# A change to a kernel

A Trainium2 kernel in raw Bass. Each change is traced through the code before it is run; then its result is given, and at the end why.

## The inputs

From the reference program:

~~~python
D_MODEL = 2048
BATCH = 1
SEQ = 512
DEPTH = 2
N_EVEN = (DEPTH + 1) // 2
N_ODD = DEPTH // 2
W_A = D_MODEL // 2
W_B = D_MODEL // 2
HEAD_DIM = 64
CONV_A = 3
CONV_B = 31
W_C = D_MODEL
POOL_WINDOWS = (2, 4, 8, 16)
N_POOL_GROUPS = len(POOL_WINDOWS)
G_C = W_C // N_POOL_GROUPS
EVEN_IN = 4 * W_A + 3 * W_B
ODD_IN = 2 * W_C
EPS = 1e-6
kernel_name = "hybrid_shortconv_conformer_pool_sandwich"
_drawn_inputs = setup_inputs
def setup_inputs(seed: int = 0) -> dict:
    key = jax.random.key(seed)
    ks = jax.random.split(key, 24)
    f32 = jnp.float32
    def nrm(k, shape, scale):
        return jax.random.normal(k, shape, f32) * scale
    def gain(k, shape):
        return 1.0 + 0.05 * jax.random.normal(k, shape, f32)
    return {
        "x": jax.random.normal(ks[0], (BATCH, SEQ, D_MODEL), f32),
        "e_norm_pre": gain(ks[1], (N_EVEN, D_MODEL)),
        "e_norm_post": gain(ks[2], (N_EVEN, D_MODEL)),
        "e_w_in": nrm(ks[3], (N_EVEN, D_MODEL, EVEN_IN), D_MODEL ** -0.5),
        "e_a_conv": nrm(ks[4], (N_EVEN, CONV_A, W_A), CONV_A ** -0.5),
        "e_b_conv": nrm(ks[5], (N_EVEN, CONV_B, W_B), CONV_B ** -0.5),
        "e_b_conv_bias": nrm(ks[6], (N_EVEN, W_B), 0.02),
        "e_b_ln_g": gain(ks[7], (N_EVEN, W_B)),
        "e_b_ln_b": nrm(ks[8], (N_EVEN, W_B), 0.02),
        "e_w_out": nrm(ks[9], (N_EVEN, W_A + W_B, D_MODEL), (W_A + W_B) ** -0.5),
        "o_norm_pre": gain(ks[10], (N_ODD, D_MODEL)),
        "o_norm_post": gain(ks[11], (N_ODD, D_MODEL)),
        "o_w_in": nrm(ks[12], (N_ODD, D_MODEL, ODD_IN), D_MODEL ** -0.5),
        "o_c_w": nrm(ks[13], (N_ODD, N_POOL_GROUPS, G_C, G_C), G_C ** -0.5),
        "o_c_b": nrm(ks[14], (N_ODD, N_POOL_GROUPS, G_C), 0.02),
        "o_c_scale": gain(ks[15], (N_ODD, W_C)),
        "o_w_out": nrm(ks[16], (N_ODD, W_C, D_MODEL), W_C ** -0.5),
    }
def setup_inputs(seed=0):
    import zlib
    import numpy as np
    out = dict(_drawn_inputs(seed))
    spreads = {}
    factors = {'e_b_conv_bias': 3.101, 'e_b_ln_b': 6.75}
    for name, (base, spread) in spreads.items():
        noise = np.random.default_rng([zlib.crc32(name.encode()), seed]).standard_normal(out[name].shape)
        drawn = base * np.exp(spread * noise) if base else spread * noise
        out[name] = __import__('jax').numpy.asarray(drawn.astype(out[name].dtype))
    for name, factor in factors.items():
        out[name] = (out[name] * factor).astype(out[name].dtype)
    return out
~~~

## The kernel

This version passes the check below. Parts that the changes do not touch are left out, as marked.

~~~python
import math
from contextlib import ExitStack
import numpy as np
import concourse.bass as bass
from concourse import mybir
F32 = mybir.dt.float32
F32R = mybir.dt.float32r
BF16 = mybir.dt.bfloat16
ALU = mybir.AluOpType
ACT = mybir.ActivationFunctionType
AX = mybir.AxisListType
P = 128
D = 2048
T = 512
TT = T // P
KT = D // P
QUARTER = KT // 4
HALF = T // 2
# ... lines 19 to 26 left out
SLOTS = 4
# ... lines 28 to 49 left out
QW = KH * HALF
# ... lines 51 to 56 left out
A_SUMS = 4
A11, A21, A12, A22 = range(4)
C11, C12, C22, C21 = A11, A21, A12, A22
SPLIT_FROM = (("c0", "c1", "c2", "c3", "b0", "b1", "b2", "b3", "c0", "c1", "c2", "c3",
               "b3", "b4", "b0", "b1", "b2", "c0", "c1", "c2", "c0", "c1", "b3", "b2",
               "b3", "b2", "c0", "c1"),
              ("c0", "c1", "c2", "c3", "b0", "b1", "b2", "b3", "c0", "c1", "c2", "c3",
               "c0", "c1", "b3", "b4", "c2", "c3", "b0", "b1", "b2", "b3", "b4", "b0",
               "c0", "c1", "c2", "c3"))
ADDED_FROM = ({8: "b4", 9: "b0", 10: "b1", 11: "b2"},
              {8: "b4", 9: "b0", 10: "b1", 11: "b2", 12: "b3", 13: "b4", 16: "b0", 17: "b1",
               20: "b3", 21: "b4", 22: "b0", 23: "b1", 24: "b1", 25: "b2", 26: "b3", 27: "b4"})
LOADED_TURN = ({0: 1, 1: 1, 2: 1, 3: 1, 4: 1, 5: 1, 6: 1, 7: 1, 12: 2, 13: 2, 14: 3, 15: 3,
                16: 3, 17: 2, 18: 2, 19: 2, 20: 3, 21: 3, 22: 3, 23: 4, 24: 4, 25: 5, 26: 4,
                27: 4},
               {0: 1, 1: 1, 2: 1, 3: 1, 4: 1, 5: 1, 6: 1, 7: 1, 14: 2, 15: 2, 18: 3, 19: 3})
FIRST_LOADS = {"c0": 4, "c1": 4, "c2": 2, "c3": 1, "b0": 3, "b1": 3, "b2": 5, "b3": 4, "b4": 2}
FIRST_ADDS = len(ADDED_FROM[0])
T2, T3, T4 = range(3)
SUMS = 3 * 4
SUM_SLOT = {4 * j + 3 + m: 3 * j + m for j in range(4) for m in range(3)}
HALF_SLAB = SLAB // 2
X11, S1, X22, S2, X12, S4, S3 = range(7)
SWAPPED_HOME = {(S4, 1): ("z2", 0), (S2, 1): ("z1", 0), (S1, 2): ("v1", 1), (X22, 0): ("v2", 1)}
PAIR_FORMS = [*((kind, p) for kind in (S1, S4, S2, S3) for p in range(2)),
              (S1, 2), (X22, 0), (X22, 1), (S2, 2), (S4, 2), (S3, 2),
              *((kind, p - 1 if kind == X22 else p)
                for p in range(3, AHEAD) for kind in (S1, X22, S2, S4, S3)),
              *((kind, p - 1 if kind == X22 else p)
                for p in range(AHEAD, PAIRS) for kind in (X11, S1, X22, S2, X12, S4, S3)),
              (X22, PAIRS - 1)]
# ... lines 88 to 94 stand in the diff
POOLED_KEPT = (12, 13, 15)
POOLED_STORES = [[j for j in range(KT) if j % 2 == n and j not in POOLED_KEPT]
                 for n in range(2)]
SILU_OUT = range(8, 14)
A_X, A_B, A_C, A_Z, B_VAL, B_GATE, B_Z = (n * W_A for n in range(7))
MID = 0
POST1 = 2 * TT
SETS = 3 * TT
NORM_ORDER = (0, 2, 1, *range(3, SETS))
VECTORS = (("conv_b", CB * CONV_B), ("conv_a", CB * CONV_A), ("bias_b", CB), ("ln_g", CB),
           ("ln_b", CB), ("c_b", KT), ("c_scale", KT), ("pre", KT))
AT_VEC = {name: sum(n for _, n in VECTORS[:i]) for i, (name, _) in enumerate(VECTORS)}
NVEC = sum(n for _, n in VECTORS)
def build(nc, x, x_t, vec, e_post, e_in, e_out, o_pre, o_post, o_in, o_cw, o_out, out):
    ctx = ExitStack()
    with ctx:
        free_from = [1152]
        def sb(name, shape, dt=F32, at=None):
            size = math.prod(shape[1:]) * (2 if dt == BF16 else 4)
            if at is None:
                at = free_from[0]
                free_from[0] = at + (size + 31) // 32 * 32
            return nc.alloc_sbuf_tensor_at(name, shape, dt, offset=at)
        def sem(name):
            return ctx.enter_context(nc.semaphore(name))
        h_at = free_from[0]
        h_hi = sb("h_hi", [P, KT, T], F32R)
        h_lo = sb("h_lo", [P, KT, T], F32R)
        rows = sb("rows", [P, KT, T])
        tok = rows[:, :, :].rearrange("p (t a) c -> p t (a c)", t=TT)
        raw = sb("raw", [P, RAW, SLAB])
# ... lines 126 to 132 left out
        diagonals = sb("diagonals", [P, TT, P])
# ... lines 134 to 144 left out
        x_sums = sb("x_sums", [P, TT])
        token_var = sb("token_var", [P, TT])
        token_power = sb("token_power", [P, TT])
# ... lines 148 to 154 left out
        kept = sb("kept", [P, 2, HALF], at=diagonals_at)
        sums = sb("sums", [P, 2, HALF], at=junk_at)
        second_p5 = sb("second_p5", [P, HALF])
# ... lines 158 to 164 left out
        x_tok = [scratch[:, n * T:n * T + D] for n in (2 * TT, 3 * TT)]
# ... lines 166 to 171 left out
        ln_diagonals = scratch[:, 6 * T:7 * T].rearrange("p (t c) -> p t c", t=TT)
# ... lines 173 to 180 left out
        y_hi, y_lo = ({name: form[:, n * SLAB:(n + 1) * SLAB]
                       for n, name in enumerate(("y11", "y21", "y12", "y22"))}
                      for form in (form_hi, form_lo))
        t_hi = {"t1": t1_hi[:, :], "t2": w_hi[:, 0, :], "t4": w_hi[:, 3, :], "t3": y_hi["y12"]}
        t_lo = {"t1": t1_lo[:, :], "t2": w_lo[:, 0, :], "t4": w_lo[:, 3, :], "t3": y_lo["y12"]}
# ... lines 186 to 192 left out
        t_sum = {**{name: rows[:, n:n + 4, :].rearrange("p a c -> p (a c)")
                    for name, n in (("t1", 0), ("y12", 4), ("t3", 4), ("y22", 8))},
                 "y11": shared["b1"], "t2": shared["c2"], "y21": shared["c3"], "t4": shared["c3"]}
        bank = [ctx.enter_context(nc.psum_tensor(f"bank{b}", [P, T], F32)) for b in range(8)]
# ... lines 197 to 203 left out
        x_loaded = [sem(f"x_loaded{p}") for p in range(KT // 2)]
        x_tok_loaded = [sem(f"x_tok_loaded{n}") for n in range(2)]
        first_loaded = [[sem(f"first_loaded{n}{j}") for j in range(4)] for n in range(RAW)]
        first_hi = sem("first_hi")
        first_lo = sem("first_lo")
        x_hi_ready = sem("x_hi_ready")
        x_lo_ready = sem("x_lo_ready")
        x_squared = sem("x_squared")
        x_var_ready = sem("x_var_ready")
        x_power_ready = sem("x_power_ready")
        x_spread = sem("x_spread")
        x_rstd_ready = sem("x_rstd_ready")
        sig_ready = sem("sig_ready")
        glu_ready = sem("glu_ready")
        silu_ready = sem("silu_ready")
        vec_loaded = sem("vec_loaded")
        resid_loaded = [sem(f"resid_loaded{t}") for t in range(TT)]
        mid_stored = sem("mid_stored")
        out_stored = sem("out_stored")
        consts_set = sem("consts_set")
        pool_done = sem("pool_done")
        raw_loaded = [sem(f"raw_loaded{s}") for s in range(RAW)]
        hi_ready = sem("hi_ready")
        lo_ready = sem("lo_ready")
        slab_done = sem("slab_done")
        h_used = sem("h_used")
        bank_free = [sem(f"bank_free{b}") for b in range(8)]
        transposed = sem("transposed")
        stat_ready = sem("stat_ready")
        mid_squared = sem("mid_squared")
        mean_squared = sem("mean_squared")
# ... lines 235 to 240 stand in the diff
        conv_done = sem("conv_done")
        csum_ready = sem("csum_ready")
        vsum_ready = sem("vsum_ready")
        ln_rstd_ready = sem("ln_rstd_ready")
        diagonals_ready = sem("diagonals_ready")
        ln_scaled = sem("ln_scaled")
        ln_silu = sem("ln_silu")
        gated = sem("gated")
        x_mid_ready = sem("x_mid_ready")
        v_used = sem("v_used")
        pool_hi_ready = sem("pool_hi_ready")
        t_summed = sem("t_summed")
        t_hi_ready = sem("t_hi_ready")
        t_lo_ready = sem("t_lo_ready")
        early_loaded = {kind: sem(f"early_loaded{kind}") for kind in (X11, S1, X12, X22)}
        early_summed = sem("early_summed")
        early_stored = sem("early_stored")
        half_loaded = {name: [sem(f"half_loaded_{name}_{n}") for n in range(2)]
                       for name in HALVES}
        s1_summed = sem("s1_summed")
        s2_summed = sem("s2_summed")
        s3_summed = sem("s3_summed")
        s4_summed = sem("s4_summed")
        form_hi_ready = sem("form_hi_ready")
        form_lo_ready = sem("form_lo_ready")
        form_done = sem("form_done")
        p1_kept = sem("p1_kept")
        p5_kept = sem("p5_kept")
        p1_p6_kept = sem("p1_p6_kept")
        v11_ready = sem("v11_ready")
# ... lines 271 to 315 left out
        def uses4(b, part, n=0):
            mid = E1A // 2 + (0 if b == 7 else 1)
            return {"stat": E1A // 2, "mid": mid, "map": mid + TT}[part] + n
# ... lines 319 to 343 left out
        def pair_bank(p, n):
            if p < AHEAD and n == 1:
                return bank[6 + p % 2][:, 0:HALF]
            if p < AHEAD:
                return bank[p][:, n // 2 * HALF:(n // 2 + 1) * HALF]
            return bank[4 * (p % 2) + n][:, 0:HALF]
# ... lines 350 to 361 left out
        def quarter(n, first=0, width=QW):
            kh, h = n // 2, n % 2
            first, count = kh * KH + first // HALF, width // HALF
            return rows[:, first:first + count, h * HALF:(h + 1) * HALF]
# ... lines 366 to 369 left out
        def chunks(ap):
            return ap.rearrange("p (k c) -> p k c", c=HALF)
        def y_bank(nb, tt):
            return bank[2 * nb + tt][:, :]
        def w_bank(nb, tt):
            return bank[4 + 2 * nb + tt][:, :]
# ... lines 376 to 382 left out
        def _(sp):
# ... lines 384 to 437 left out
            def load_early(i):
                if i == 0:
                    sp.wait_ge(x_squared, TT)
# ... lines 441 to 624 left out
            sp.wait_ge(normed, 2 * TT)
            sp.wait_ge(mid_stored, 2 * 16 * TT)
# ... lines 627 to 634 left out
            sp.wait_ge(t_lo_ready, T_SPLIT["t1"])
            sp.wait_ge(t_summed, T_SUMS["t2"])
            load_form(S1, 2)
            load_form(X22, 0)
            for f, (kind, p) in enumerate(PAIR_FORMS):
                if p == PAIRS - 1 and kind in (S2, X12, S4, S3, X22):
                    continue
                if f == 2:
                    sp.wait_ge(t_summed, T_SUMS["t3"])
# ... lines 644 to 710 left out
            sp.wait_ge(bank_free[7], uses4(7, "map", 0) + 2)
# ... lines 712 to 717 left out
            sp.wait_ge(bank_free[7], uses4(7, "map", 1) + 2)
# ... lines 719 to 722 left out
            for t in range(TT):
                low_done(1, 25 + min(t, 2))
                if t == TT - 1:
# ... lines 726 to 728 left out
            for t in range(TT):
                row = out[t * P:(t + 1) * P, :]
                first, second = (C11, C12) if t < 2 else (C21, C22)
                if t < TT - 1:
                    for n, c in enumerate((first, second)):
                        sp.wait_ge(out_ready, 2 * t + n + 1)
                        sp.dma_start(row[:, n * NH:(n + 1) * NH]
                                     .rearrange("p (k c) -> p k c", c=HALF), c_half(c, t % 2))\
                            .then_inc(out_stored, 16)
                else:
                    for n, c in enumerate((first, second)):
                        for nb in range(2):
                            sp.wait_ge(out_ready, 2 * t + 2 * n + nb + 1)
                            sp.dma_start(row[:, n * NH + nb * T:n * NH + (nb + 1) * T]
                                         .rearrange("p (k c) -> p k c", c=HALF),
                                         c_block(c, nb, 1)).then_inc(out_stored, 16)
            sp.wait_ge(out_stored, 16 * (2 * (TT - 1) + 4))
        @block.gpsimd
        def _(pool):
# ... lines 748 to 765 left out
            nc.gpsimd.tensor_tensor(token_power[:, :], token_var[:, :],
                                    minus_half[:, 0:1].to_broadcast([P, TT]),
# ... lines 768 to 779 left out
            pool.wait_ge(bank_free[4], uses4(4, "stat") + 2)
# ... lines 781 to 790 left out
            pool.wait_ge(bank_free[5], uses4(5, "stat") + 2)
            nc.gpsimd.tensor_tensor(token_power[:, :], token_var[:, :],
                                    minus_half[:, 0:1].to_broadcast([P, TT]),
                                    ALU.pow).then_inc(ln_rstd_ready, 1)
            powers(MID, 2 * TT)
            pool.wait_ge(normed, 2 * TT)
# ... lines 797 to 831 left out
            powers(POST1, TT)
        @block.tensor
        def _(pe):
# ... lines 835 to 848 left out
            def feature_major(step, moving, order=range(KT), used_at=None, before=None,
                              first=0, used=None):
                for q in range(SLOTS):
                    pe.wait_ge(lo_ready, step * SLOTS + (q + 1))
                    pe.wait_ge(bank_free[first + q], step + 1 if used is None else used)
                    for i, k in enumerate(order):
                        if before is not None:
                            before(q, i)
                        last = product(bank[first + q][:, :], weights(q, k, P), moving(k),
# ... lines 858 to 861 left out
            def transposes(t, row):
                for j in range(4):
                    pe.wait_ge(normed, 2 * t + j // 2 + 1)
                    pe.wait_ge(bank_free[4 + j], uses4(4 + j, "mid", t) + 1)
                    for i in range(4):
                        k = 4 * j + i
                        last = nc.tensor.transpose(bank[4 + j][:, i * P:(i + 1) * P],
                                                   row[:, k * P:(k + 1) * P], ident[:, :])
                    last.then_inc(transposed, 1)
            def keep_warm(count):
                for _ in range(count):
                    nc.tensor.matmul(bank[0][:, 0:P], ones[:, :], ident[:, :],
                                     start=True, stop=True)
            def first_product(q, k):
# ... lines 876 to 880 left out
                last = product(bank[4 + q][:, :], weights(q, k, P), operand(k),
# ... lines 882 to 894 left out
            def x_spread_out(q, k):
                if (q, k) == (0, 2 * QUARTER):
                    pe.wait_ge(diagonals_ready, TT)
                    nc.tensor.matmul(bank[R_BANK][:, :], ones[:, :], diagonals[:, :, :],
# ... lines 899 to 908 left out
            pe.wait_ge(bank_free[4], uses4(4, "stat") + 1)
            nc.tensor.matmul(bank[4][:, :], ones[:, :], csum, start=True, stop=True)\
# ... lines 911 to 914 left out
            pe.wait_ge(bank_free[5], uses4(5, "stat") + 1)
            for t in range(TT):
                last = nc.tensor.matmul(bank[5][:, t:t + 1], vsum[:, t * P:(t + 1) * P],
# ... lines 918 to 920 left out
            pe.wait_ge(diagonals_ready, 2 * TT)
            pe.wait_ge(bank_free[6], uses4(6, "stat") + 1)
            nc.tensor.matmul(bank[6][:, :], ones[:, :], ln_diagonals,
# ... lines 924 to 930 left out
            def form(layer, slot, k, tt):
                first = SLOT_AT[layer][slot] * QW + k * HALF + tt * P
# ... lines 933 to 962 left out
                            lambda tt: pe.wait_ge(c11_ready, at + 2 * nb + tt + 1))
                for nb in range(2):
                    seventh(layer, 12 + 4 * nb, lambda tt: y_bank(nb, tt), "A", "s2", False,
                            lambda tt: pe.wait_ge(c11_ready, at + 2 * nb + tt + 1))
                    seventh(layer, 14 + 4 * nb, lambda tt: w_bank(nb, tt), "B", "s4", False,
                            lambda tt: pe.wait_ge(w1_ready, at + 2 * nb + tt + 1))
                for nb in range(2):
                    seventh(layer, 20 + 2 * nb, lambda tt: y_bank(nb, tt), "C", "s3", False,
                            lambda tt: pe.wait_ge(c12_ready, at + 2 * nb + tt + 1))
                for tt in range(2):
                    for nb in range(2):
                        pe.wait_ge(c22_ready, at + 2 * nb + tt + 1)
                        for p in range(2):
                            s = 24 + 2 * nb + p
                            if tt == 0:
                                pe.wait_ge(lo_ready, FIRST[layer] + s + 1)
                                pe.wait_ge(a_lo_ready, FORMS[layer]["a22"][0])
                            last = four(layer, y_bank(nb, tt), "A", s, tt, False)
                            if tt == 1:
                                last.then_inc(slab_done, 1)
                            elif p == 1:
                                last.then_inc(chain_done, 1)
                        between(tt, nb)
            def first_transposes(tt, nb):
                if tt == 0:
                    transposes(nb, x_resid[nb])
            def mid_split(h, k):
                if k % QUARTER == 0:
                    b = 4 + k // QUARTER
                    pe.wait_ge(bank_free[b], uses4(b, "mid", (h + 1) * TT // 2) + 1)
            def ahead_slab(q):
# ... lines 994 to 1001 stand in the diff
                    m = h_halves[0][:, 0, k, :], h_halves[1][:, 0, k, :]
                    last = product(pair_bank(q, 0 if k < KH else 2),
                                   weights(AHEAD_SLOT[q], k, P), m, k == 0, k % KH == KH - 1,
                                   True)
                last.then_inc(slab_done, 1)
            projection(0, AT_E2 + 1, lambda b: uses4(b, "mid") + 1, first_transposes)
            for q in range(AHEAD):
                ahead_slab(q)
                if q == 0:
                    transposes(2, x_resid[2])
            def half_product(kind, p, dst, m, fresh):
                f = AT_FORM[kind, p]
                pe.wait_ge(form_lo_ready, f + 1)
                hi, lo = ring(w_hi, f), ring(w_lo, f)
                for k in range(KH):
                    last = product(dst, (hi[:, k * P:(k + 1) * P], lo[:, k * P:(k + 1) * P]),
                                   (m[0][:, k * HALF:(k + 1) * HALF],
                                    m[1][:, k * HALF:(k + 1) * HALF]),
                                   fresh and k == 0, k == KH - 1, True)
                last.then_inc(form_done, 1)
            def y_part(name):
                return y_hi[name], y_lo[name]
            def t_part(name):
                pe.wait_ge(t_lo_ready, T_SPLIT[name])
                return t_hi[name], t_lo[name]
            def pair_bank_free(p, n, evicted):
                if (p, n) == (AHEAD + 1, 2):
                    pe.wait_ge(v12_ready, AHEAD - 1)
                elif p < AHEAD + 2:
                    early = n + (4 if p % 2 else 0)
                    pe.wait_ge(z21_silu, early + 1)
                    pe.wait_ge(v11_ready, early + 1)
                else:
                    pe.wait_ge(evicted, p - 1)
            def last_of_pair(p):
                pe.wait_ge(z22_ready, p + 1)
                half_product(X22, p, pair_bank(p, 0), t_part("t4"), False)
# ... lines 1039 to 1044 stand in the diff
            def product_s2(p):
                pe.wait_ge(p1_kept, p + 1)
                if p < AHEAD:
                    pe.wait_ge(v11_ready, p + 1)
                half_product(S2, p, pair_bank(p, 0), t_part("t2"), False)
            def product_s4(p):
                pe.wait_ge(p5_kept, p + 1)
                half_product(S4, p, pair_bank(p, 1), y_part("y22"), False)
            def product_s3(p):
                pe.wait_ge(p1_p6_kept, p + 1)
                half_product(S3, p, pair_bank(p, 0), t_part("t3"), False)
            for p in range(2):
                product_s1(p)
            for p in range(2):
                product_s4(p)
            for p in range(2):
                product_s2(p)
            for p in range(2):
                product_s3(p)
            for p in range(2, AHEAD):
                product_s1(p)
                if p == 2:
                    last_of_pair(0)
                last_of_pair(p - 1)
                product_s2(p)
                product_s4(p)
                product_s3(p)
            for p in range(AHEAD, PAIRS):
                y, u, w = (pair_bank(p, n) for n in range(3))
                pair_bank_free(p, 0, z21_silu)
                half_product(X11, p, y, y_part("y11"), True)
                pair_bank_free(p, 1, v12_ready)
                half_product(S1, p, u, t_part("t1"), True)
# ... lines 1078 to 1080 left out
                half_product(X12, p, w, y_part("y21"), True)
                product_s4(p)
                product_s3(p)
            for g in range(NG):
# ... lines 1085 to 1090 left out
                for k in range(4):
# ... lines 1092 to 1094 left out
                    for m in range(4):
                        b = half + m
                        if k == 0:
                            used = uses4(b, "map", g // 2) if half else AT_O1 + g // 2
# ... lines 1099 to 1101 left out
                        last = product(bank[b][:, :], w, operand(4 * g + k), k == 0, k == 3)
                last.then_inc(slab_done, 1)
            projection(1, AT_O2 + 2, lambda b: uses4(b, "map", 2) + 1, lambda tt, nb: None)
        @block.scalar
        def _(act):
# ... lines 1107 to 1111 left out
            def split(slot, n, turn):
                act.wait_ge(raw_loaded[slot % RAW], turn * 16)
                act.wait_ge(slab_done, done(n - SLOTS) + 1)
                nc.scalar.activation(w_hi[:, slot, :], raw[:, slot % RAW, :], ACT.Copy)\
# ... lines 1116 to 1120 left out
            def h_rounded(t):
                for j in range(4):
                    act.wait_ge(transposed, 4 * t + j + 1)
                    nc.scalar.activation(
                        h_halves[0][:, t // 2, 4 * j:4 * j + 4, t % 2 * P:(t % 2 + 1) * P],
                        bank[4 + j][:, :].rearrange("p (k c) -> p k c", c=P), ACT.Copy)\
# ... lines 1127 to 1130 left out
            def first_split(q, j):
                act.wait_ge(first_loaded[q % RAW][j], 16 * (q // RAW + 1))
                part = slice(j * T, (j + 1) * T)
                nc.scalar.activation(w_hi[:, q, part], raw[:, q % RAW, part], ACT.Copy)\
# ... lines 1135 to 1187 left out
            for i in range(E1B):
# ... lines 1189 to 1193 left out
                if i == 0:
                    act.wait_ge(stat_ready, 1)
                    nc.scalar.activation(mean, bank[4][:, :], ACT.Copy, scale=1.0 / W_A)\
                        .then_inc(bank_free[4], 1)
            def a_high(layer, slot, first, src):
                width = src.shape[1] * HALF
                at = SLOT_AT[layer][slot] * QW + first
                nc.scalar.activation(chunks(form_hi[:, at:at + width]), src, ACT.Copy)\
                    .then_inc(a_hi_ready, 1)
            def high(layer, s):
                act.wait_ge(slab_done, done(FIRST[layer] + s - SLOTS) + 1)
                nc.scalar.activation(w_hi[:, s % SLOTS, :], buffers[layer][SPLIT_FROM[layer][s]],
                                     ACT.Copy).then_inc(hi_ready, 1)
# ... lines 1207 to 1248 left out
            def first_sums(layer, nb):
                for tt in range(2):
                    turn_done(layer, 1 + 2 * nb, tt)
                    nc.scalar.activation(c_block(C11, nb, tt), chunks(y_bank(nb, tt)), ACT.Copy)\
                        .then_inc(y1_ready, 1)
            def second_sums(layer, nb):
                for tt in range(2):
                    turn_done(layer, 13 + 4 * nb, tt)
                    nc.scalar.activation(c_block(C12, nb, tt), chunks(y_bank(nb, tt)), ACT.Copy)\
                        .then_inc(y2_ready, 1)
            def first_products(layer, nb):
                for tt in range(2):
                    turn_done(layer, 9 + 2 * nb, tt)
                    nc.scalar.activation(c_block(C22, nb, tt), chunks(w_bank(nb, tt)), ACT.Copy)\
# ... lines 1263 to 1326 left out
            def mid_squares(t):
                for n, c in enumerate((C11, C12) if t < 2 else (C21, C22)):
# ... lines 1329 to 1332 left out
                            act.wait_ge(mid_squared, count)
                        nc.scalar.activation(chunks(junk[:, 1, :]), c_block(c, nb, t % 2),
                                             ACT.Square,
                                             accum_out=sumsq[:, MID + 2 * t + 1,
                                                             2 * n + nb:2 * n + nb + 1])\
                            .then_inc(mid_squared, 1)
                    act.dma_start(x_mid[t * P:(t + 1) * P, n * NH:(n + 1) * NH]
                                  .rearrange("p (k c) -> p k c", c=HALF), c_half(c, t % 2))\
                        .then_inc(mid_stored, 16)
            high_ready(0, 24)
            high_ready(0, 25)
            mid_squares(0)
            high_ready(0, 26)
            mid_squares(1)
            high_ready(0, 27)
            c_squares(0, C22, 0, c22_ready, 8)
            c_squares(0, C22, 1, c22_ready, 10)
            h_rounded(0)
            act.dma_start(x_resid[3], x[3 * P:4 * P, :]).then_inc(resid_loaded[3], 16)
            last_squares(0, 0)
            h_rounded(1)
            split_ahead(AT_O1 - 1, 1, STEPS)
            mid_squares(2)
            split_ahead(AT_O1 - 1, 2, STEPS)
            last_squares(0, 1)
            split_ahead(AT_O1 - 1, 3, STEPS)
            split_ahead(AT_O1, 0, STEPS)
            mid_squares(3)
            h_rounded(2)
            def ahead_split(q):
                act.wait_ge(raw_loaded[q % RAW], (AT_AHEAD // RAW - 15 + q // RAW) * 16)
# ... lines 1364 to 1372 stand in the diff
            def form_high(f):
                kind, p = PAIR_FORMS[f]
                if f < RING:
                    act.wait_ge(slab_done, done(AT_AHEAD + 4 + f // 2 + 1))
                else:
                    act.wait_ge(form_done, f - RING + 1)
                if p < AHEAD or kind in (X11, X12, X22):
                    name, n = form_home(kind, p)
                    act.wait_ge(half_loaded[name][n], 16 * half_turn(kind, p))
                elif kind == S1:
                    act.wait_ge(s1_summed, p - AHEAD + 1)
                elif kind == S2:
                    act.wait_ge(s2_summed, p - AHEAD + 1)
                elif kind == S4:
                    act.wait_ge(s4_summed, p - AHEAD + 1)
                elif kind == S3:
                    act.wait_ge(s3_summed, p - AHEAD + 1)
                nc.scalar.activation(ring(w_hi, f), form_source(kind, p), ACT.Copy)\
                    .then_inc(form_hi_ready, 1)
            def keep_p1(p):
                act.wait_ge(v11_ready, p)
                nc.scalar.activation(p1, pair_bank(p, 0), ACT.Copy).then_inc(p1_kept, 1)
            def keep(f):
                kind, p = PAIR_FORMS[f]
                y, u = pair_bank(p, 0), pair_bank(p, 1)
                if kind == X11:
                    act.wait_ge(form_done, f + 1)
                    keep_p1(p)
                elif kind == S1:
                    act.wait_ge(form_done, f + 1)
                    if p != 1:
                        act.wait_ge(z22_ready, p)
                    nc.scalar.activation(p5_of(p), u, ACT.Copy).then_inc(p5_kept, 1)
# ... lines 1406 to 1409 left out
                elif kind == S2:
                    act.wait_ge(form_done, f + 1)
                    act.wait_ge(v12_ready, p)
                    nc.scalar.activation(p1_p6, y, ACT.Copy).then_inc(p1_p6_kept, 1)
            def silu_halves(p):
                j = p
                act.wait_ge(form_done, AT_FORM[X22, p] + 1)
                if j in SILU_OUT and j - 2 in SILU_OUT:
                    act.wait_ge(silu_stored[j % 2], 16 * ((j - SILU_OUT[0]) // 2))
                nc.scalar.activation(silu_row(j)[:, 0:HALF], pair_bank(p, 0), ACT.Silu)\
                    .then_inc(z21_silu, 1)
                act.wait_ge(z22_ready, p + 1)
                nc.scalar.activation(silu_row(j)[:, HALF:T], z22_of(p), ACT.Silu)\
                    .then_inc(z22_silu, 1)
            def silu_scaled(p):
                j = p
                act.wait_ge(z21_silu, p + 1)
                act.wait_ge(z22_silu, p + 1)
                nc.scalar.activation(silu_row(j), silu_row(j), ACT.Identity, bias=0.0,
                                     scale=col("c_scale", j)).then_inc(z_ready, 1)
            def pooled_rounded(g):
                used = ((X11, "y11"), (X12, "y21"), (S3, "y12"), (S4, "y22"))[g][0]
                act.wait_ge(form_done, AT_FORM[used, PAIRS - 1] + 1)
                act.wait_ge(pooled_loaded[g], 16)
                if g == NG - 1:
                    act.wait_ge(v_used, KT + 1)
                for k in range(4 * g, 4 * g + 4):
                    nc.scalar.activation(h_hi[:, k, :], rows[:, k, :], ACT.Copy)\
                        .then_inc(pool_hi_ready, 1)
            def map_split(g, f):
                act.wait_ge(form_done, f + 1)
# ... lines 1441 to 1451 stand in the diff
                kind, p = PAIR_FORMS[f]
                if kind == X22:
                    silu_halves(p)
                else:
                    keep(f)
                if f + RING <= last_form:
                    form_high(f + RING)
                if kind == X22:
                    silu_scaled(p)
                elif (kind, p) == (S4, 0):
                    t_high("t3")
                elif (kind, p) == (S2, 0):
                    t_high("t4")
                if p == PAIRS - 1:
                    if kind == S2:
                        map_split(0, f)
                    elif kind == X12:
                        pooled_rounded(0)
                    elif kind == S4:
                        map_split(1, f)
                        pooled_rounded(1)
            def mapped_rounded(g):
                for m in range(4):
                    b = 4 + m if g % 2 else m
                    used = uses4(b, "map", g // 2) if g % 2 else AT_O1 + g // 2
                    act.wait_ge(bank_free[b], used + 2)
                first = g % 2 * QW // 2
                a_high(1, "A" if g < 2 else "B", first,
                       quarter(A11 if g < 2 else A12, first, QW // 2))
            pooled_rounded(2)
            silu_halves(PAIRS - 1)
# ... lines 1483 to 1503 left out
        def _(dve):
# ... lines 1505 to 1521 left out
            def h_rest(t):
                for j in range(4):
# ... lines 1524 to 1526 left out
                    nc.vector.tensor_tensor(
                        h_halves[1][at], bank[4 + j][:, :].rearrange("p (k c) -> p k c", c=P),
                        f32(h_halves[0][at]), ALU.subtract).then_inc(bank_free[4 + j], 1)
            def make_diagonals(dst):
                for t in range(TT):
# ... lines 1532 to 1557 left out
            dve.wait_ge(x_squared, TT)
# ... lines 1559 to 1566 left out
            link(nc.vector.tensor_copy(x_rstd, bank[R_BANK][:, :]))
# ... lines 1568 to 1605 left out
            for c in range(E1A):
# ... lines 1607 to 1610 left out
                nc.vector.tensor_tensor(sig, bank[first][:, :], x_rstd, ALU.mult)\
                    .then_inc(bank_free[first], 1)
                dve.wait_ge(slab_done, done(c * SLOTS + 2))
                nc.vector.tensor_tensor(glu[:, PAD:], bank[first + 1][:, :], x_rstd, ALU.mult)\
# ... lines 1615 to 1637 left out
                nc.vector.tensor_tensor(a_c, bank[first + 2][:, :], x_rstd2, ALU.mult)\
# ... lines 1639 to 1643 left out
                nc.vector.tensor_tensor(prod[:, PAD:], bank[first + 3][:, :], a_c, ALU.mult)\
# ... lines 1645 to 1657 left out
            def scaled(q, step, n, buf):
# ... lines 1659 to 1662 left out
                nc.vector.tensor_tensor(sz[buf], bank[q][:, :], x_rstd, ALU.mult)\
# ... lines 1664 to 1677 left out
            for i in range(E1B):
                step = i + E1A
                for q in range(SLOTS):
# ... lines 1681 to 1683 left out
                    if q % 2 == 0:
# ... lines 1685 to 1687 left out
                        nc.vector.tensor_tensor(tile(c), tile(c), bank[q][:, :], ALU.mult)\
# ... lines 1689 to 1695 left out
                    if i == E1B - 2 and q == SLOTS - 1:
                        dve.wait_ge(stat_ready, 2)
                        nc.vector.tensor_scalar(token_var[:, :], bank[5][:, 0:TT], 1.0 / W_A, EPS,
# ... lines 1699 to 1704 left out
            nc.vector.tensor_copy(ln_rstd, bank[6][:, :]).then_inc(bank_free[6], 1)
            dve.wait_ge(bank_free[6], uses4(6, "stat") + 2)
            def a_low(layer, slot, first, src, n):
                width = src.shape[1] * HALF
# ... lines 1709 to 1778 left out
            def gain(layer, dst, src, first, squares):
                width = dst.shape[1] * HALF
# ... lines 1781 to 1868 left out
            def mid_scaled(t):
# ... lines 1870 to 1872 left out
                for m, c in enumerate((C11, C12) if t < 2 else (C21, C22)):
                    nc.vector.scalar_tensor_tensor(
                        out=chunks(x_resid[t][:, m * NH:(m + 1) * NH]), in0=c_half(c, t % 2),
                        scalar=rstd[:, n:n + 1], in1=chunks(gain_next[:, m * NH:(m + 1) * NH]),
                        op0=ALU.mult, op1=ALU.mult).then_inc(normed, 1)
# ... lines 1878 to 1920 left out
            def y_joined(name):
                dve.wait_ge(t_summed, T_SUMS[name] - 1)
                nc.vector.tensor_tensor(t_sum[name], f32(y_hi[name]), f32(y_lo[name]), ALU.add)\
                    .then_inc(t_summed, 1)
# ... lines 1925 to 1929 left out
            for j in range(4):
                dve.wait_ge(bank_free[4 + j], uses4(4 + j, "mid", 2) + 1)
            y_joined("y11")
            split_ahead(AT_O1 - 1, 3)
            mid_added(3)
            split_ahead(AT_O1, 0)
            h_rest(2)
            mid_mean(3)
            mid_scaled(3)
            dve.wait_ge(transposed, 4 * 3)
            y_joined("y21")
            ahead_low(4)
            h_rest(3)
            def window_sum(window):
                src, step = v_row, 1
                while step < window:
                    dst = sum_a if src is not sum_a else sum_b
                    link(nc.vector.tensor_tensor(
                        dst[:, PAD:], src[:, PAD:], src[:, PAD - step:PAD - step + T],
                        ALU.add))
                    src, step = dst, 2 * step
            def pooled(j, window):
                src = (sum_b, sum_a)[WINDOWS.index(window) % 2 == 0]
                start = src[:, PAD:PAD + window]
                rest = slice(PAD + window, PAD + T)
                at = POOLED_TILE[j]
                if j not in POOLED_KEPT and pooled_stores(j) > 1:
                    dve.wait_ge(pooled_stored[j % 2], 16 * (pooled_stores(j) - 1))
                nc.vector.scalar_tensor_tensor(
                    out=rows[:, at, window:], in0=src[:, rest], scalar=1.0 / window,
                    in1=v_of(j)[:, rest], op0=ALU.mult, op1=ALU.subtract)
                link(nc.vector.tensor_tensor(start, start, inv_count[:, 0:window], ALU.mult))
                nc.vector.tensor_tensor(rows[:, at, 0:window], start,
# ... lines 1963 to 1968 stand in the diff
            def t_low(name):
                dve.wait_ge(t_hi_ready, T_SPLIT[name])
                nc.vector.tensor_tensor(t_lo[name], t_sum[name], f32(t_hi[name]), ALU.subtract)\
                    .then_inc(t_lo_ready, 1)
            def form_low(f):
                kind, p = PAIR_FORMS[f]
                dve.wait_ge(form_hi_ready, f + 1)
                nc.vector.tensor_tensor(ring(w_lo, f), form_source(kind, p), f32(ring(w_hi, f)),
                                        ALU.subtract).then_inc(form_lo_ready, 1)
            def pair_sum(dst, first, second, op, p, summed):
                nc.vector.tensor_tensor(form_source(dst, p), first, form_source(second, p), op)\
                    .then_inc(summed, 1)
            def prepared(f):
                form_low(f)
                kind, p = PAIR_FORMS[f]
                if p < AHEAD:
                    return
                n = p - AHEAD + 1
                if kind == X11:
                    dve.wait_ge(half_loaded["z1"][p % 2], 16 * half_turn(S1, p))
                    dve.wait_ge(half_loaded["z2"][p % 2], 16 * half_turn(X22, p))
                    dve.wait_ge(form_lo_ready, AT_FORM[S3, p - 1] + 1)
                    pair_sum(S3, form_source(X11, p), S1, ALU.subtract, p, s3_summed)
                    dve.wait_ge(s3_summed, n)
                    pair_sum(S1, form_source(S1, p), X22, ALU.add, p, s1_summed)
                elif kind == S1:
                    dve.wait_ge(s1_summed, n)
                    pair_sum(S2, form_source(S1, p), X11, ALU.subtract, p, s2_summed)
                elif kind == X12:
                    dve.wait_ge(s2_summed, n)
                    dve.wait_ge(form_lo_ready, f + 1)
                    pair_sum(S4, form_source(X12, p), S2, ALU.subtract, p, s4_summed)
            def v11(p):
                if p >= AHEAD:
                    dve.wait_ge(form_done, AT_FORM[X12, p] + 1)
                dve.wait_ge(p1_kept, p + 1)
                dve.wait_ge(v_used, p if 1 <= p < AHEAD - 1 else p + 1)
                nc.vector.tensor_tensor(v_of(p)[:, PAD:PAD + HALF], p1, pair_bank(p, 2), ALU.add)\
                    .then_inc(v11_ready, 1)
            def v12(p):
                dve.wait_ge(form_done, AT_FORM[S4, p] + 1)
                dve.wait_ge(p1_p6_kept, p + 1)
                nc.vector.tensor_tensor(v_of(p)[:, PAD + HALF:], p1_p6, pair_bank(p, 1), ALU.add)\
                    .then_inc(v12_ready, 1)
            def pair_pooled(p):
                window = WINDOWS[p // 4]
                if p < PAIRS - 1:
                    dve.wait_ge(window_summed, p + 1)
                else:
                    dve.wait_ge(v11_ready, p + 1)
                    dve.wait_ge(v12_ready, p + 1)
                    window_sum(window)
                pooled(p, window)
            def z22_sum(p):
                dve.wait_ge(form_done, AT_FORM[S3, p] + 1)
                dve.wait_ge(p5_kept, p + 1)
                if p > 1:
                    dve.wait_ge(z22_silu, p)
                nc.vector.tensor_tensor(z22_of(p), p5_of(p), pair_bank(p, 0), ALU.add)\
                    .then_inc(z22_ready, 1)
            def map_low(g):
                split(g, AT_MAP + g)
            def pooled_low(first, last):
                dve.wait_ge(pool_hi_ready, last)
# ... lines 2033 to 2052 stand in the diff
                kind, p = PAIR_FORMS[f]
                if kind == S3:
                    z22_sum(p)
                if f + RING <= last_form:
                    prepared(f + RING)
                if (kind, p) == (S1, 1):
                    t_joined("t3", "y22", "y12")
                elif (kind, p) == (S4, 0):
                    v11(1)
                    t_low("t3")
                elif (kind, p) == (S4, 1):
                    t_joined("t4", "y21", "t2")
                elif (kind, p) == (S2, 0):
                    v12(0)
                elif (kind, p) == (S2, 1):
                    v12(1)
                    t_low("t4")
                elif (kind, p) == (S3, 0):
                    pair_pooled(0)
                elif kind == S1 and 2 <= p < AHEAD:
                    if p < AHEAD - 1:
                        v11(p)
                    pair_pooled(p - 1)
                    if p == AHEAD - 1:
                        v11(p)
                elif kind == X12:
                    v11(p)
                elif kind == S4:
                    v12(p)
                if kind == S2 and p == PAIRS - 1:
                    map_low(0)
# ... lines 2084 to 2092 left out
            def group(g):
# ... lines 2094 to 2097 left out
                for m in range(4):
                    j, b = 4 * g + m, (4 + m if g % 2 else m)
                    nc.vector.scalar_tensor_tensor(
                        out=rows[:, j, :], in0=bank[b][:, :], scalar=col("c_b", j),
# ... lines 2102 to 2108 left out
            def finished(t, dst, first, gains):
                width = dst.shape[1] * HALF
# ... lines 2111 to 2134 left out
            for b in range(8):
                dve.wait_ge(bank_free[b], uses4(b, "map", 2) + 1 if b >= 4 else AT_O2 + 2)
# ... lines 2137 to 2203 left out
~~~

## The check

Each version is built for the chip and then run in the instruction-level simulator with its race detector on. The run must end, and the outputs must be finite and agree with the reference within bounds. A version can fail by a data race, a semaphore race, a deadlock, NaN or inf, wrong values, a read of memory that it has not written, or a refusal by the build. The simulator fills memory that was never written with NaN and refuses most reads of bytes that still belong to an earlier tile.

## Change 1, to the kernel above

~~~diff
--- before.py
+++ after.py
@@ -88,7 +88,8 @@
 AT_FORM = {form: n for n, form in enumerate(PAIR_FORMS)}
 EARLY_FROM = 1
 HALVES = ("v1", "v2", "z1", "z2", "s3")
-T_SUMS = {"y11": 1, "y21": 2, "y12": 3, "t1": 4, "y22": 5, "t2": 6, "t3": 7, "t4": 8}
+T_SUMS = {"y11": 1, "y21": 2, "t1": 3, "t2": 4, "t3": 5, "t4": 6}
+Y_COPIED = {"t1": 6, "t2": 8, "t3": 8, "t4": 8}
 T_SPLIT = {"t1": 1, "t2": 2, "t3": 3, "t4": 4}
 POOLED_TILE = {j: j if j in (12, 13, 15) else 4 + j % 2
                for j in range(KT)}
@@ -235,6 +236,7 @@
         rstd_ready = sem("rstd_ready")
         normed = sem("normed")
         h_hi_ready = sem("h_hi_ready")
+        y_copied = sem("y_copied")
         dve_done = sem("dve_done")
         seeded_b = sem("seeded_b")
         seeded_a = sem("seeded_a")
@@ -994,8 +996,11 @@
                 pe.wait_ge(lo_ready, AT_AHEAD + q + 1)
                 pe.wait_ge(bank_free[q],
                            AT_O1 + 1 if q < SLOTS else uses4(q, "mid", TT) + 1)
+                if q >= SLOTS:
+                    pe.wait_ge(y_copied, q + 1)
                 for k in range(KT):
                     if (q, k) == (SLOTS - 1, KH):
+                        pe.wait_ge(y_copied, 4)
                         transposes(3, x_resid[3])
                     if q == 0:
                         mid_split(0, k)
@@ -1039,6 +1044,7 @@
             def product_s1(p):
                 if p < 2:
                     pe.wait_ge(bank_free[6 + p], uses4(6 + p, "mid", TT) + 1)
+                    pe.wait_ge(y_copied, 7 + p)
                 else:
                     pe.wait_ge(v12_ready, p - 1)
                 half_product(S1, p, pair_bank(p, 1), t_part("t1"), True)
@@ -1364,9 +1370,21 @@
                 act.wait_ge(slab_done, done(AT_AHEAD + q - 3) + 1)
                 nc.scalar.activation(w_hi[:, AHEAD_SLOT[q], :], raw[:, q % RAW, :], ACT.Copy)\
                     .then_inc(hi_ready, 1)
+            def y_copy(t):
+                for j in range(4):
+                    act.wait_ge(bank_free[4 + j], uses4(4 + j, "mid", t + 1) + 1)
+                    y = t_sum[("y12", "y22")[j // 2]].rearrange("p (k c) -> p k c", c=HALF)
+                    nc.scalar.activation(
+                        y[:, j % 2 * 4:j % 2 * 4 + 4, t % 2 * P:(t % 2 + 1) * P],
+                        bank[4 + j][:, :].rearrange("p (k c) -> p k c", c=P), ACT.Copy)\
+                        .then_inc(y_copied, 1)
             ahead_split(4)
+            act.wait_ge(mid_stored, 2 * 16 * TT)
+            act.wait_ge(normed, 2 * TT)
+            y_copy(2)
             h_rounded(3)
             ahead_split(5)
+            y_copy(3)
             def t_high(name):
                 act.wait_ge(t_summed, T_SUMS[name])
                 nc.scalar.activation(t_hi[name], t_sum[name], ACT.Copy).then_inc(t_hi_ready, 1)
@@ -1441,11 +1459,11 @@
                 split(g, AT_MAP + g, MAP_TURN[g])
             act.wait_ge(slab_done, done(AT_AHEAD) + 1)
             keep_p1(0)
+            t_high("t1")
             form_high(0)
-            t_high("t1")
+            t_high("t2")
             form_high(1)
             form_high(2)
-            t_high("t2")
             form_high(3)
             last_form = len(PAIR_FORMS) - 1
             for f in range(last_form):
@@ -1963,6 +1981,7 @@
                                         v_of(j)[:, PAD:PAD + window], ALU.subtract)\
                     .then_inc(v_used, 1)
             def t_joined(name, first, second):
+                dve.wait_ge(y_copied, Y_COPIED[name])
                 dve.wait_ge(t_summed, T_SUMS[name] - 1)
                 nc.vector.tensor_tensor(t_sum[name], t_sum[first], t_sum[second], ALU.subtract)\
                     .then_inc(t_summed, 1)
@@ -2033,20 +2052,15 @@
                 nc.vector.tensor_tensor(h_lo[:, first:last, :], rows[:, first:last, :],
                                         f32(h_hi[:, first:last, :]), ALU.subtract)\
                     .then_inc(pool_lo_ready, 1)
-            dve.wait_ge(mid_stored, 2 * 16 * TT)
-            for j in range(4):
-                dve.wait_ge(bank_free[4 + j], uses4(4 + j, "mid", TT) + 1)
-            y_joined("y12")
             ahead_low(5)
             t_joined("t1", "y12", "y11")
+            t_joined("t2", "y22", "t1")
             prepared(0)
             t_low("t1")
             prepared(1)
-            y_joined("y22")
+            t_low("t2")
             prepared(2)
-            t_joined("t2", "y22", "t1")
             v11(0)
-            t_low("t2")
             prepared(3)
             last_form = len(PAIR_FORMS) - 1
             for f in range(last_form):
~~~

### Trace

1. Hunks in order.
 - `T_SUMS` loses `y12` and `y22` and becomes y11 1, y21 2, t1 3, t2 4, t3 5, t4 6. `Y_COPIED` is new.
 - Semaphore `y_copied` is new.
 - PE `ahead_slab` gains waits on `y_copied`: `q + 1` for q >= SLOTS, and 4 before `transposes(3, ...)`.
 - PE `product_s1` waits for 7 + p when p < 2.
 - ACT gains `y_copy(t)`, copying banks 4..7 into `t_sum["y12"]` (rows 4:8) and `t_sum["y22"]` (rows 8:12). Waits on `mid_stored` and `normed` precede it.
 - ACT moves `t_high("t1")` ahead of `form_high(0)` and `t_high("t2")` ahead of `form_high(1)`.
 - DVE `t_joined` waits for `y_copied`.
 - DVE drops its `mid_stored` and `bank_free` waits and both y joins. t2's join and low part move earlier.

2. Values in `y_copy`. `h_rounded` puts bank 4+j into features 4j..4j+3 of half `t // 2`, at columns `t % 2 * P`. Slabs of the form are y11, y21, y12, y22, so half 1 with k 0..7 is y12 and k 8..15 is y22. For t = 2, j = 0: y12 chunks 0:4, columns 0:128. For t = 3, j = 3: `("y12","y22")[1]`, chunks 4:8, columns 128:256. Eight chunks of 256 make 2048 floats, the four rows of 512 behind the name. All 8 calls cover both tiles. The old value was hi + lo of the same bank contents, so the copy gives the same number to rounding. ACT reads fp32 PSUM and writes fp32 SBUF, which is legal.

3. Does the copy read a bank in the right state? `transposes(t)` waits for `uses4(.., "mid", t) + 1`, and `h_rest(t)` adds one, giving `uses4(.., "mid", t + 1) + 1`. That is the value in `y_copy`, so the DVE read of that bank has ended before ACT reads it. No two engines meet in the bank.

4. Who overwrites the banks next? After t = 2 it is `transposes(3)`, now behind `y_copied` 4. Copies count 1..4 for banks 4..7, so 4 covers all. After t = 3, slab q = 4 writes bank 4 and waits for 5, which is bank 4's copy; q = 5 waits for 6, bank 5's copy. `pair_bank(0, 1)` is bank 6, wait 7; `pair_bank(1, 1)` is bank 7, wait 8. Every bank is matched. ACT alone increments, its queue is strict FIFO per the Trainium skill's PSUM page, and the thresholds follow that order.

5. Rows 4:12 are written earlier than before, at tile 2. They hold quarters of C. Could a C reader remain? `mid_scaled` is the last printed DVE reader; its call for t = 3 brings `normed` to 2 * 4 = 8, the value ACT waits for. `mid_added(3)` and `mid_mean(3)` stand before it on DVE. The stores to `x_mid` are 8 DMAs of 16 = 128 = `2 * 16 * TT`, a full count. ACT's own squares come earlier in its stream and feed the chain ending in `normed`. This place closes.

6. Removed DVE waits. `t_joined("t1", ...)` writes rows 0:4, which also held C under store. It waits for `y_copied` 6, and ACT raised that only after `mid_stored`, so the protection carries over. y12 needs copies 1, 2, 5, 6, so 6 is right; t2 and t3 read y22, whose last copy is 8, so 8 is right. t4 reads y21 and t2, covered by `t_summed`.

7. `t_summed` order on DVE: y11, y21, t1, t2, then t3 at (S1, 1) and t4 at (S4, 1). That gives 1..6, matching the table. t2 reads t1 on the same engine and waits for 3, so the write is visible. t3 writes in place over y12, as its alias says, after t1 has read it. y_lo of y12 is later overwritten by `t_low("t3")`; `h_rest(3)` is ordered before it through `bank_free`, ACT and `y_copied`.

8. Is there a cycle? ACT: `ahead_split(4)` needs slab 1 done; then `normed` 8 needs DVE through `mid_scaled(3)`, which follows `h_rest(2)`, fed by `h_rounded(2)`, already earlier on ACT. PE has run `transposes(2)` after slab 0. PE waits in slab 3 for `y_copied` 4, which ACT then supplies. `h_rounded(3)` needs those transposes; DVE does `y_joined("y21")` after `transposed` 12, `ahead_low(4)`, then `h_rest(3)`. ACT's `ahead_split(5)` needs slab 2, done before the transposes. `y_copy(3)` needs `h_rest(3)`. PE's slab 4 needs the fifth copy, and its low part is already made. Slab 5 needs `ahead_low(5)`, which stands before the t1 wait. No cycle.

9. The reordered tail. ACT: t1 high, form 0, t2 high, forms 1, 2, 3. DVE: t1, t2, `prepared(0)`, t1 low, `prepared(1)`, t2 low, `prepared(2)`, `v11(0)`, `prepared(3)`. `prepared(0)` needs form 0, which waits for slab 4. t2 high needs sum 4, already issued by DVE. Low counts keep t1 = 1, t2 = 2. It advances.

10. Does t2 in `w_hi[:, 0, :]` land on a weight still in use? It was written after `form_high(2)`, which waits for slab 5; now only `form_high(0)`, slab 4, precedes it. Slot 0 would be endangered only by slab 5. `AHEAD_SLOT` is not printed. `ahead_split(5)` waits for slab 2, `ahead_split(4)` for slab 1, and forms 0, 1 and 2, 3 wait for slabs 4 and 5. With t2 in slot 0 and t4 in slot 3, the ring of four half slabs fits only slots 1 and 2, which these waits then release. So slab 5 fits slot 2, and slabs up to 4 are finished when t2 is written. `w_lo` slot 0 is written after `t_hi_ready` 2, later still.

11. SP loads (S1, 2) and (X22, 0) after `t_lo_ready` 1 and t2's sum. `SWAPPED_HOME` puts them in v1[1] and v2[1]. If those overlay rows 0:4, t1's readers are its high and low parts and t2, all covered. Rows still holding y22 are guarded by the later t3 wait at f == 2. The exact addresses, and what else `shared["c2"]` overlays while forms 0 and 1 are read, are left out. t2 and the early forms already coexisted: `prepared(3)` and later ran with t2 live.

12. Weighing. Bank reuse, counts, row reuse and progress all close on printed lines. The riskiest new access is `y_copy(2)` writing rows 4:12 ahead of tile 3, closed by `act.wait_ge(normed, 2 * TT)` beside the `mid_stored` wait. Residual risk sits in the unprinted homes of `c2` and of slot 0. The forecast is a pass.

Verdict before the run: it passes the check (chance of passing: 82 in 100).

### Result

The version passed the check.

## Why change 1 passed

A near version deadlocked:

~~~text
DeadlockException: Deadlock detected!
simulate(): machine quiescent with 42 timeline(s) still parked — deadlock:
  core 0 I-10497: parked on SemWait { wait: SyncWait { sync_type: semaphore, id: 199, ant_name: Some("form_hi_ready"), wait_mode: sem_ge_imm, wait_value: Some(2), wait_reg: None }, receive_overhead_ns: 7 }
  core 0 I-4105: parked on SemWait { wait: SyncWait { sync_type: semaphore, id: 200, ant_name: Some("form_lo_ready"), wait_mode: sem_ge_imm, wait_value: Some(2), wait_reg: None }, receive_overhead_ns: 29 }
~~~

From that version to this one:

~~~diff
--- before.py
+++ after.py
@@ -2055,10 +2055,10 @@
             ahead_low(5)
             t_joined("t1", "y12", "y11")
+            t_joined("t2", "y22", "t1")
             prepared(0)
             t_low("t1")
             prepared(1)
-            t_joined("t2", "y22", "t1")
+            t_low("t2")
             prepared(2)
-            t_low("t2")
             v11(0)
             prepared(3)
~~~

The fragile place is the new hand-over between the two engines' streams. ACT now runs `t_high("t1")`, `form_high(0)`, `t_high("t2")`, `form_high(1)`. `t_high("t2")` waits for `t_summed` at `T_SUMS["t2"]`, which is 4, so `form_high(1)` cannot issue before DVE has produced that sum. DVE's `prepared(1)` runs `form_low(1)`, which waits for `form_hi_ready` 2. The line that keeps this right is `t_joined("t2", "y22", "t1")` ahead of `prepared(0)`.

The near version had that line after `prepared(1)`. DVE then stood at `form_hi_ready` 2, ACT stood before `form_high(1)` at `t_summed` 4, and the sum lay behind DVE's own wait. The message fits: the wait for `form_hi_ready` 2 is likely `form_low(1)`, and the wait for `form_lo_ready` 2 is likely PE's `half_product` for (S1, 1), form 1. The pair is not named; ACT's wait is not among the lines printed.

The rule comes from the code: each engine's waits block its later instructions. The other moved line, `t_low("t2")`, needs `t_hi_ready` 2, raised on ACT before `form_high(1)`; its old place after `prepared(2)` would likely not have deadlocked alone (not run).

The trace in hindsight. Step 9 decided it: it set both orders side by side and found "t2 high needs sum 4, already issued by DVE", which is the edge that the near version lacked.

Step 11 is false in "t2 and the early forms already coexisted": before the change `t_joined("t2", "y22", "t1")` came after `prepared(2)`, so forms 0, 1 and 2 were read before t2 was written. Only form 3 onward shared time with t2.

Step 10 rested on a guess, "the ring of four half slabs fits only slots 1 and 2", since `RING` and `AHEAD_SLOT` are not printed. The result settles both doubts for the simulator: no race or wrong value arose from t2's home or from slot 0. It settles nothing about the chip.

To carry over. When a change reorders a producer's and a consumer's streams, list the waits of both engines in issue order. Check that each sum one engine waits for is issued by the other before that engine's own wait on the first one's later output.
